# A change to a kernel

A Trainium2 kernel in Tile for eight cores. Each change is traced through the code before it is run; then its result is given, and at the end why.

## The inputs

From the reference program:

~~~python
D_MODEL = 1024
BATCH = 1
SEQ = 1024
DEPTH = 1
DEC_BATCH = 1
DEC_SEQ = 2048
PAST_LEN = 128
MIX_WIDTH = 2 * D_MODEL
W_A = MIX_WIDTH // 2
W_B = MIX_WIDTH - W_A
CHUNK = 128
A_HEADS = 4
A_HEAD_DIM = W_A // A_HEADS
B_GROUP_CH = 16
B_GROUPS = W_B // B_GROUP_CH
B_STATE = 64
N_DIR = 2
PROJ_COLS = 3 * W_A + 2 * W_B
EPS = 1e-6
DT_MIN = 1e-3
DT_MAX = 1e-1
kernel_name = "hymba_gmlp_s5_bidir_encoder"
_drawn_inputs = setup_float32
def setup_float32(seed: int = 0) -> dict:
    key = jax.random.key(0)
    ks = jax.random.split(key, 24)
    f32 = jnp.float32
    x_prompt = jax.random.normal(ks[0], (BATCH, SEQ, D_MODEL), f32)
    x_sample = jax.random.normal(ks[1], (DEC_BATCH, DEC_SEQ, D_MODEL), f32)
    norm_g = 1.0 + 0.05 * jax.random.normal(ks[2], (DEPTH, D_MODEL), f32)
    w_in = jax.random.normal(ks[3], (DEPTH, D_MODEL, PROJ_COLS), f32) * D_MODEL ** -0.5
    ln_g = 1.0 + 0.05 * jax.random.normal(ks[4], (DEPTH, W_A), f32)
    ln_b = 0.02 * jax.random.normal(ks[5], (DEPTH, W_A), f32)
    w_s = jax.random.normal(ks[6], (DEPTH, A_HEADS, CHUNK, CHUNK), f32) * CHUNK ** -0.5
    b_s = 1.0 + 0.1 * jax.random.normal(ks[7], (DEPTH, A_HEADS, CHUNK), f32)
    shp = (DEPTH, N_DIR, B_GROUPS, B_STATE)
    lam_re = -0.5 + 0.01 * jax.random.normal(ks[8], shp, f32)
    lam_im = math.pi * jnp.arange(B_STATE, dtype=f32) + 0.01 * jax.random.normal(ks[9], shp, f32)
    log_dt = jax.random.uniform(ks[10], (DEPTH, N_DIR, B_GROUPS), f32,
                                math.log(DT_MIN), math.log(DT_MAX))
    bshp = (DEPTH, N_DIR, B_GROUPS, B_STATE, B_GROUP_CH)
    b_re = jax.random.normal(ks[11], bshp, f32) * (2 * B_GROUP_CH) ** -0.5
    b_im = jax.random.normal(ks[12], bshp, f32) * (2 * B_GROUP_CH) ** -0.5
    cshp = (DEPTH, N_DIR, B_GROUPS, B_GROUP_CH, B_STATE)
    c_re = jax.random.normal(ks[13], cshp, f32) * (2 * B_STATE) ** -0.5
    c_im = jax.random.normal(ks[14], cshp, f32) * (2 * B_STATE) ** -0.5
    d_skip = jax.random.normal(ks[15], (DEPTH, W_B), f32)
    w_glu = jax.random.normal(ks[16], (DEPTH, W_B, W_B), f32) * W_B ** -0.5
    b_glu = 0.02 * jax.random.normal(ks[17], (DEPTH, W_B), f32)
    w_out = jax.random.normal(ks[18], (DEPTH, MIX_WIDTH, D_MODEL), f32) * MIX_WIDTH ** -0.5
    final_g = 1.0 + 0.05 * jax.random.normal(ks[19], (D_MODEL,), f32)
    return {"x_prompt": x_prompt, "x_sample": x_sample, "norm_g": norm_g, "w_in": w_in,
            "ln_g": ln_g, "ln_b": ln_b, "w_s": w_s, "b_s": b_s,
            "lam_re": lam_re, "lam_im": lam_im, "log_dt": log_dt,
            "b_re": b_re, "b_im": b_im, "c_re": c_re, "c_im": c_im,
            "d_skip": d_skip, "w_glu": w_glu, "b_glu": b_glu, "w_out": w_out,
            "final_g": final_g}
def setup_float32(seed=0):
    import zlib
    import numpy as np
    out = dict(_drawn_inputs(seed))
    spreads = {}
    factors = {'ln_g': 4.592,
     'ln_b': 8.0,
     'lam_re': 64.0,
     'lam_im': 38.792,
     'log_dt': 39.864,
     'b_re': 55.056,
     'b_im': 55.0,
     'c_re': 55.032,
     'c_im': 55.112,
     'b_glu': 64.0,
     'b_s': 3.395,
     'w_glu': 2.717}
    for name, (base, spread) in spreads.items():
        noise = np.random.default_rng([zlib.crc32(name.encode()), seed]).standard_normal(out[name].shape)
        drawn = base * np.exp(spread * noise) if base else spread * noise
        out[name] = __import__('jax').numpy.asarray(drawn.astype(out[name].dtype))
    for name, factor in factors.items():
        out[name] = (out[name] * factor).astype(out[name].dtype)
    return out
def setup_inputs():
    return {k: jnp.asarray(v).astype(jnp.bfloat16) for k, v in setup_float32(0).items()}
~~~

## The kernel

This version passes the check below. Parts that the changes do not touch are left out, as marked.

~~~python
import math
from concourse import bass, mybir
from concourse.masks import make_identity
from concourse.kernels.custom_comms.mesh import tile_mesh_einops_device
from concourse.kernels.custom_comms.operand import DstId, remote_transfer
from concourse.libnrt import PhysicalAddress, get_dma_mask_from_physical, logical_to_physical_core_id
BF = mybir.dt.bfloat16
F32 = mybir.dt.float32
ACT = mybir.ActivationFunctionType
ALU = mybir.AluOpType
AX = mybir.AxisListType
GROUPS = [list(range(8))]
ALL = ("core_a", "core_b", "hbm")
EPS = 1e-6
MAGIC = 12582912.0
def input_shard_spec():
    return {
        "x_prompt": (None, ALL, None),
        "x_sample": (None, ALL, None),
        "lam_re": (None, None, ALL, None),
        "lam_im": (None, None, ALL, None),
        "log_dt": (None, None, ALL),
# ... lines 23 to 28 left out
def kernel(tc, ins, outs):
    ET = mybir.EngineType
    with tc.manual_schedule(engines={ET.PE, ET.Activation, ET.SP, ET.Pool, ET.DVE}):
        build(tc, ins, outs)
def build(tc, ins, outs):
    nc = tc.nc
    P = 128
    V, G, S = nc.vector, nc.gpsimd, nc.scalar
    from contextlib import ExitStack
    with ExitStack() as es:
        wp = es.enter_context(tc.sbuf_pool(name="w", bufs=1))
        sp = es.enter_context(tc.sbuf_pool(name="s", bufs=1))
        rot = es.enter_context(tc.sbuf_pool(name="rot", bufs=2))
        ps = es.enter_context(tc.psum_pool(name="ps", bufs=1))
        dr = es.enter_context(tc.tile_pool(name="dr", bufs=1, space=bass.MemoryType.DRAM))
        def st(shape, dt=BF, name=None):
            return sp.tile(shape, dt, name=name)
        def s8(name, w=8):
            return st([P, w], F32, name=name)
        def tt(o, a, b, op, e=V):
            e.tensor_tensor(o, a, b, op=op)
        def psum(tag, shape, dt=F32, bufs=1):
            return ps.tile(shape, dt, name=tag, tag=tag, bufs=bufs)
        w_in = ins["w_in"][0, :, :].rearrange("(k p) c -> p k c", p=P)
        def load_w(name, src, c0, tag, pieces=2, e=nc.sync):
            t = wp.tile([P, 8, 1024], BF, name=name, tag=tag)
            n = 1024 // pieces
            for i in range(pieces):
                e.dma_start(out=t[:, :, n * i : n * i + n], in_=src[:, :, c0 + n * i : c0 + n * i + n])
            return t
        x_sb = sp.tile([P, 3, 1024], BF, name="x_sb", tag="XS")
        S.dma_start(out=x_sb[:, 0, :], in_=ins["x_prompt"][0, :, :])
        w_x = wp.tile([P, 8, 1024], BF, name="w_x", tag="wA")
# ... lines 62 to 65 left out
        wsn = sp.tile([P, 4, P], BF, name="wsn", tag="WSN")
# ... lines 67 to 94 left out
        w_v = wp.tile([P, 8, 1024], BF, name="w_v", tag="wC")
# ... lines 96 to 107 left out
        def rstd_of(dst, src, scale, bias, tag):
            t = rot.tile([P, 1], F32, name="rs_" + tag)
            V.tensor_scalar(t[:], src, scale, bias, op0=ALU.mult, op1=ALU.add)
            G.tensor_tensor(dst, t[:], mhalf[:], op=ALU.pow)
        hT = sp.tile([P, 8, 384], BF, name="hT", tag="T3")
# ... lines 113 to 115 left out
        def sq_x(j):
            ss = rot.tile([P, 1], F32, name="ss")
            junk = rot.tile([P, 1024], BF, name="junk", tag="ob", bufs=1)
            S.activation(junk[:], x_sb[:, j, :], ACT.Square, accum_out=ss[:])
            return ss
        def rs_x(ss):
            rs = rot.tile([P, 1], F32, name="rs")
            rstd_of(rs[:], ss[:], 1.0 / 1024, EPS, "x")
            return rs
        def nrm_x(j, rs):
            xn = rot.tile([P, 1024], BF, name="xn", tag="xn")
            V.tensor_scalar(xn[:], x_sb[:, j, :], rs[:], None, op0=ALU.mult)
            return xn
        def tr_x(j, xn):
            tp = psum("tp", [P, 8, P], BF) if j == 2 else psum("y", [P, 8, P], BF, bufs=2)
            for k in range(8):
                nc.tensor.transpose(tp[:, k, :], xn[:, k * P : (k + 1) * P], ident[:])
            return tp
        def ev_x(j, tp):
            V.tensor_tensor(
                hT[:, :, j * P : (j + 1) * P], tp[:], ng.unsqueeze(2).to_broadcast([P, 8, P]), op=ALU.mult
            )
        xb = sp.tile([P, 3, 1024], BF, name="xb", tag="T1")
        def x_b(i, j):
            pt = psum("mm", [P, 512], bufs=3)
            for k in range(8):
                nc.tensor.matmul(
                    pt[:], hT[:, k, j * P : (j + 1) * P], w_x[:, k, 512 * i : 512 * i + 512],
                    start=k == 0, stop=k == 7,
                )
            S.copy(xb[:, j, 512 * i : 512 * i + 512], pt[:])
        warm = psum("u", [P, P], F32, bufs=2)
        def warm_up(n):
            for i in range(n):
                nc.tensor.matmul(warm[:], ident[:], ident[:], start=True, stop=True)
# ... lines 151 to 199 left out
        tt(angk[:, :, 0:16], kk[:], bc(fr_[:], 16), ALU.mult)
        V.tensor_copy(angk[:, :, 16:17], fr_[:].unsqueeze(2))
        x_b(0, 0)
        tp2 = tr_x(2, xn2)
# ... lines 204 to 206 left out
        ck = st([P, 8, 17], F32, name="ck")
        V.tensor_scalar(n1k[:], angk[:], MAGIC, None, op0=ALU.add)
        V.scalar_tensor_tensor(n1k[:], n1k[:], MAGIC, angk[:], op0=ALU.subtract, op1=ALU.subtract)
        phi = s8("phi")
        V.tensor_scalar(phi[:], fr_[:], 8.0, None, op0=ALU.mult)
        V.tensor_scalar(nf[:], phi[:], MAGIC, None, op0=ALU.add)
        V.scalar_tensor_tensor(phi[:], nf[:], MAGIC, phi[:], op0=ALU.subtract, op1=ALU.subtract)
        V.tensor_scalar(phi[:, 0:4], phi[:, 0:4], -1.0, None, op0=ALU.mult)
        den, t8 = s8("den"), s8("t8")
        tt(den[:], lre, lre, ALU.mult)
        tt(t8[:], lim, lim, ALU.mult)
        tt(den[:], den[:], t8[:], ALU.add)
        V.reciprocal(den[:], den[:])
        S.activation(sk[:], n1k[:], ACT.Sin, scale=-6.2831845)
# ... lines 221 to 223 left out
        tabc = sp.tile([P, 8, 256], BF, name="tabc", tag="TC")
        tabs = sp.tile([P, 8, 256], BF, name="tabs", tag="TS")
        angt = sp.tile([P, 6, 256], F32, name="angt", tag="uT")
        angu = sp.tile([P, 2, 256], F32, name="angu", tag="yT0")
        angs = {d: angt[:, n] if n < 6 else angu[:, n - 6] for n, d in enumerate((0, 4, 1, 5, 2, 6, 3, 7))}
        rnd = {}
        def table_ang(d):
            S.mul(angs[d], kidx[:], phi[:, d : d + 1])
            rnd[d] = rot.tile([P, 256], F32, name="rnd", tag=("a1", "a2")[d // 4])
            S.activation(rnd[d][:], kidx[:], ACT.Identity, scale=phi[:, d : d + 1], bias=magic[:])
        def table_arg(d):
            V.scalar_tensor_tensor(angs[d], rnd[d][:], MAGIC, angs[d], op0=ALU.subtract, op1=ALU.subtract)
        def table_sin(d):
            S.activation(tabs[:, d, :], angs[d], ACT.Sin, scale=-6.2831845)
            S.activation(angs[d], angs[d], ACT.Sin, scale=3.1415925)
            S.activation(angs[d], angs[d], ACT.Square)
            if d % 4:
                table_cos(d, G)
        def table_cos(d, e):
            e.tensor_scalar(tabc[:, d, :], angs[d], -2.0, 1.0, op0=ALU.mult, op1=ALU.add)
        x_b(0, 1)
        table_ang(0)
        x_b(0, 2)
        cps = psum("y", [P, 2, P], BF, bufs=2)
        for i in range(2):
            nc.tensor.transpose(cps[:, i, :], cnat[:, i, :], ident[:])
        x_b(1, 0)
        xall_p = dr.tile([1024, P], BF, name="xall_p")
        xall_s = dr.tile([2048, P], BF, name="xall_s")
        tile_mesh_einops_device(
            tc, xall_p[:], xb[:, 0, :], rearrange="R p (S c) -> S (R p) c", sizes={"S": 8},
            replica_groups=GROUPS, stream="xp",
        )
        table_ang(4)
        table_ang(1)
        xk = sp.tile([P, 3, 1024], BF, name="xk", tag="T2")
        tt(ck[:], ck[:], ck[:], ALU.mult)
        h2 = s8("h2")
        V.tensor_scalar(h2[:], ck[:, :, 16], 2.0, None, op0=ALU.mult)
        V.tensor_scalar(ck[:], ck[:], -2.0, 1.0, op0=ALU.mult, op1=ALU.add)
        pr = st([P, 8, 17], F32, name="pr")
        pi = st([P, 8, 17], F32, name="pi")
        tt(pr[:], magk[:], ck[:], ALU.mult)
        tt(pi[:], magk[:], sk[:], ALU.mult)
        npi = st([P, 8, 8], F32, name="npi")
        V.tensor_scalar(npi[:], pi[:, :, 8:16], -1.0, None, op0=ALU.mult)
        cT = st([P, 2, 8, 16], F32, name="cT")
        crn = st([P, 2, 8, 16], name="crn")
        V.tensor_copy(cT[:, 0].rearrange("p x c -> p (x c)"), cps[:, 0])
        V.tensor_scalar(cT[:, 1].rearrange("p x c -> p (x c)"), cps[:, 1], -1.0, None, op0=ALU.mult)
        V.tensor_copy(crn[:], cT[:])
        nr, ni, fr, fi = s8("nr"), pi[:, :, 16], s8("fr"), s8("fi")
        V.scalar_tensor_tensor(nr[:], magk[:, :, 16], 1.0, th[:], op0=ALU.add, op1=ALU.mult)
        tt(nr[:], nr[:], ck[:, :, 16], ALU.mult)
        tt(nr[:], nr[:], h2[:], ALU.subtract)
        tt(fr[:], nr[:], lre, ALU.mult)
        tt(t8[:], ni, lim, ALU.mult)
        tt(fr[:], fr[:], t8[:], ALU.add)
        tt(fr[:], fr[:], den[:], ALU.mult)
        tt(fi[:], ni, lre, ALU.mult)
# ... lines 284 to 292 left out
        tt(tb[:], bnat[:, 0], bc(fi[:], 16), ALU.mult)
        tt(bb[:, 1], bb[:, 1], tb[:], ALU.add)
        def outer(dst, a, b_, e, pair, halves, parts=(0, 1)):
            for h in halves:
                r = slice(4 * h, 4 * h + 4)
                ar_, ai_ = (t[:, r].unsqueeze(3).to_broadcast([P, 4, 8, 16]) for t in a)
                br_, bi_ = (b_[:, i, r].unsqueeze(2).to_broadcast([P, 4, 8, 16]) for i in range(2))
                for i in parts:
                    ta, tb2 = pair()
                    e.tensor_tensor(ta, ar_, (br_, bi_)[i], op=ALU.mult)
                    e.tensor_tensor(tb2, ai_, (bi_, br_)[i], op=ALU.mult)
                    e.tensor_tensor(dst[:, i, r], ta, tb2, op=(ALU.subtract, ALU.add)[i])
        win = sp.tile([P, 2, 8, 8, 16], BF, name="win", tag="W4")
        og = sp.tile([P, 2, 4, 8, 16], F32, name="og", tag="zbT")
        pair_v = lambda: [rot.tile([P, 4, 8, 16], F32, name="ov", tag="xr")[:] for _ in range(2)]
# ... lines 308 to 323 left out
        def b_blk():
            G.memset(bblk[:], 0.0)
            for g in range(2):
                r = slice(64 * g, 64 * g + 64)
                G.tensor_copy(bblk[r, :, :, g, :], bb[r])
        tile_mesh_einops_device(
            tc, xall_s[:].rearrange("(r j p) c -> r j p c", r=8, j=2), xb[:, 1:3, :],
            rearrange="R p j (S c) -> S R j p c", sizes={"S": 8}, replica_groups=GROUPS, stream="xs",
        )
        nc.sync.dma_start(out=xk[:, 0, :], in_=xall_p[:].rearrange("(k s) c -> k (s c)", s=8))
        nc.sync.dma_start(out=w_v[:, :, 0:512], in_=w_in[:, :, 1024:1536])
        nc.sync.dma_start(out=xk[:, 1:3, :], in_=xall_s[:].rearrange("(t k s) c -> k t (s c)", t=2, s=8))
        w_zb = load_w("w_zb", w_in, 4096, "wA")
        nc.sync.dma_start(out=w_v[:, :, 512:1024], in_=w_in[:, :, 1536:2048])
        nc.sync.dma_start(out=vec2[8:9, :], in_=ins["d_skip"][:, :])
        nc.sync.dma_start(out=vec2[0:8, :], in_=ins["b_glu"][0, :].rearrange("(k p) -> k p", p=P))
        nc.sync.dma_start(out=wsn[:], in_=ins["w_s"][0, :, :, :].rearrange("h p q -> p h q"))
        lng_b = sp.tile([P, 1024], BF, name="lng_b", tag="W4")
        nc.sync.dma_start(out=lng_b[:], in_=ins["ln_g"][:, :].to_broadcast([P, 1024]))
        lnb2 = st([2, 1024], name="lnb2")
        rank2 = st([2, 4, P], name="rank2")
        G.memset(lnb2[:], 1.0)
        nc.sync.dma_start(out=lnb2[0:1, :], in_=ins["ln_b"][:, :])
        nc.sync.dma_start(out=rank2[1:2], in_=ins["b_s"][:, :, :])
        nc.sync.dma_start(out=fg_b[:], in_=ins["final_g"][:].unsqueeze(0).to_broadcast([P, 1024]))
        for g in range(2):
            nc.sync.dma_start(
                out=x_sb[64 * g : 64 * g + 64, 2, :].rearrange("p (h c) -> p h c", h=2),
                in_=ins["x_sample"][0, P : 2 * P, 512 * g : 512 * g + 512].rearrange("(h t) c -> t h c", h=2),
            )
        pair = st([P, P], F32, name="pair")
        tt(pair[:, 0:64], ident[:, 0:64], ident[:, 64:128], ALU.add, G)
        G.tensor_copy(pair[:, 64:128], pair[:, 0:64])
        fgh = []
        def load_fgh():
            t = sp.tile([P, 512], BF, name="fgh", tag="WSN")
            for g in range(2):
                nc.sync.dma_start(
                    out=t[64 * g : 64 * g + 64, :],
                    in_=ins["final_g"][512 * g : 512 * g + 512].unsqueeze(0).to_broadcast([64, 512]),
                )
            fgh.append(t)
        ones = st([P, 1], name="ones")
        G.memset(ones[:], 1.0)
        def late_vec():
            vps2 = psum("y", [P, 32], BF, bufs=2)
            nc.tensor.transpose(vps2[:, 0:9], vec2[0:9, :], ident[32:41, 32:41])
            V.tensor_scalar(vt[:, 32:40], vps2[:, 0:8], 0.5, None, op0=ALU.mult)
            V.tensor_copy(vt[:, 40:41], vps2[:, 8:9])
        outer(wout, (pr[:, :, 8:16], npi[:]), cT, G, pair_g, (1,))
# ... lines 374 to 379 left out
        def win_T(i):
            wt = psum("y", [P, 8, P], BF, bufs=2)
            for d in range(8):
                nc.tensor.transpose(wt[:, d, :], win[:, i, d].rearrange("p s c -> p (s c)"), ident[:])
            S.copy(winT[:, i], wt[:])
        kdr = dr.tile([P, 240], BF, name="kdr")
        toep = st([P, 8, P], name="toep")
        def lags():
            kps = psum("mm", [P, 240], bufs=3)
            for r in range(4):
                o = kps[32 * r : 32 * r + 32, :]
# ... lines 391 to 393 left out
                for i in range(2):
                    mm = [
                        (o[:, 0:112], lb[i], wout[:, i, 4 + r, 1:8, :].rearrange("p t c -> p (t c)")),
                        (o[:, 112:128], lb[i], crn[:, i, 4 + r, :]),
                        (o[:, 112:128], lf[i], crn[:, i, r, :]),
                        (o[:, 128:240], lf[i], wout[:, i, r, 0:7, :].rearrange("p t c -> p (t c)")),
                    ]
                    for n, (oo, l, rr) in enumerate(mm):
                        nc.tensor.matmul(
                            oo, l, rr, start=first, stop=i == 1 and n == 3,
                            skip_group_check=True, tile_position=(0, 32 * r),
                        )
# ... lines 406 to 408 left out
            V.scalar_tensor_tensor(
                kall[:, 112:128], mask16[:], dsk, kps[:, 112:128], op0=ALU.mult, op1=ALU.add
            )
            nc.sync.dma_start(out=kdr[:], in_=kall[:])
            for s in range(8):
                nc.sync.dma_start(
                    out=toep[16 * s : 16 * s + 16, :, :],
                    in_=kdr[:, 16 * (7 - s) : 16 * (7 - s) + 128].rearrange("(g c) f -> c g f", c=16),
                )
        X8 = sp.tile([P, 8, 384], BF, name="X8", tag="X8")
        xgs = {}
        def x_g(t):
            xg = xgs[t] = rot.tile([P, 8, 8, 16], BF, name="xg", tag="xn")
            S.copy(xg[:], xk[:, t, :].rearrange("k (s g c) -> k g s c", s=8, c=16))
        def x_8(t):
            tp = psum("y", [P, 8, P], BF, bufs=2)
            xg = xgs[t]
            for g in range(8):
                nc.tensor.transpose(tp[:, g, :], xg[:, g].rearrange("k s c -> k (s c)"), ident[:])
            V.tensor_copy(X8[:, :, t * P : (t + 1) * P], tp[:])
        def scan(seq, r, before_h=None):
            k0, n, c0 = ((0, 128, 2), (128, 256, 134))[seq]
            ub = rot.tile([P, 2, 2, n], BF, name="ub", tag="ub", bufs=3)
            for d in range(2):
                dp = d * 4 + r
                up = psum("u", [P, 2, 256], bufs=2)
                for g in range(2):
                    for i in range(2):
                        nc.tensor.matmul(
                            up[64 * g : 64 * g + 64, i, 0:n],
                            winT[:, i, dp, 64 * g : 64 * g + 64],
                            X8[:, 2 * r + g, k0 : k0 + n],
                            start=i == 0, stop=i == 1, skip_group_check=True, tile_position=(0, 64 * g),
                        )
                S.copy(ub[:, :, d, :], up[:, :, 0:n])
            tc_, ts_ = (t[:].rearrange("p (d r) k -> p d r k", d=2)[:, :, r, 0:n] for t in (tabc, tabs))
            a1 = rot.tile([P, 2, n], BF, name="a1", tag="a1")
            a2 = rot.tile([P, 2, n], BF, name="a2", tag="a2")
            if seq == 0 and r == 0:
                table_cos(0, V)
                table_cos(4, V)
            gg = rot.tile([P, 2, 2, n], BF, name="up_", tag="up_")
            tt(a1[:], ub[:, 0], tc_, ALU.mult)
            tt(a2[:], ub[:, 1], ts_, ALU.mult)
            tt(gg[:, 0], a1[:], a2[:], ALU.add)
            tt(a1[:], ub[:, 1], tc_, ALU.mult)
            tt(a2[:], ub[:, 0], ts_, ALU.mult)
            tt(gg[:, 1], a1[:], a2[:], ALU.subtract)
            for i in range(2):
                for d in range(2):
# ... lines 459 to 462 left out
                    V.tensor_tensor_scan(
                        o, rho[:, dp : dp + 1].to_broadcast([P, n]), o, 0.0, op0=ALU.mult, op1=ALU.add
                    )
            if before_h:
                before_h()
            for i, op in ((0, ALU.subtract), (1, ALU.add)):
                b1 = rot.tile([P, 2, n], BF, name="b1", tag="b1")
                b2 = rot.tile([P, 2, n], BF, name="b2", tag="b2")
# ... lines 471 to 475 left out
        def y_out(t):
            yp = [psum("y", [P, 4, P], bufs=2) for _ in range(2)]
            for g in range(8):
                nc.tensor.matmul(
                    yp[g % 2][:, g // 2, :], X8[:, g, t * P : (t + 1) * P], toep[:, g, :],
                    start=g < 2, stop=False, skip_group_check=True,
                )
            c0 = 2 if t == 0 else 134 + (t - 1) * P
            for r in range(4):
                for d in range(2):
                    cc = c0 - 1 if d == 0 else c0 + 1
                    for i in range(2):
                        for g in range(2):
                            rows = slice(64 * g, 64 * g + 64)
                            nc.tensor.matmul(
                                yp[g][:, r, :], hb[rows, i, d * 4 + r, cc : cc + P],
                                wout[rows, i, d * 4 + r].rearrange("p t c -> p (t c)"),
                                start=False, stop=r == 3 and d == 1 and i == 1, skip_group_check=True,
                                tile_position=(64 * g, 0),
                            )
            yk = yks[t] = rot.tile([P, 8, P], BF, name="yk", tag="yk")
# ... lines 497 to 501 left out
        def y_T(t):
            if t == 0:
                yTs[0] = sp.tile([P, 1, 1024], BF, name="yT0", tag="yT0")
            if t == 1:
                yTs[1] = sp.tile([P, 2, 1024], BF, name="yT1", tag="TC")
            yT = yTs[min(t, 1)]
            tp = psum("tp", [P, 8, P], BF)
            for s in range(8):
                nc.tensor.transpose(tp[:, s, :], yks[t][:, s, :], ident[:])
            S.mul(yT[:, max(t - 1, 0), :].rearrange("c (k s) -> c k s", s=8), tp[:].rearrange("c s k -> c k s"), 0.5)
        gyall = sp.tile([P, 3072], BF, name="gyall", tag="T2")
        gyp = gyall[:, 0:1024].rearrange("p (s f) -> p s f", s=8)
        gys = gyall[:, 1024:3072].rearrange("p (s f) -> p s f", s=8)
        def send_y(seq):
            src = yTs[seq][:].rearrange("c t f -> c (t f)")
            tile_mesh_einops_device(
                tc, (gyp, gys)[seq][:], src.rearrange("c (s f) -> c s f", s=8),
                rearrange="R P S F -> S P R F", replica_groups=GROUPS, stream=f"y{seq}",
            )
        uT = sp.tile([P, 8, 384], BF, name="uT", tag="uT")
        zT = st([P, 8, 384], name="zT")
        zbT = st([P, 8, 384], name="zbT")
        def proj_T(w, c, func, dst):
            pt = psum("mm", [P, 384], bufs=3)
            for k in range(8):
                nc.tensor.matmul(pt[:], w[:, k, c * P : (c + 1) * P], hT[:, k, :], start=k == 0, stop=k == 7)
            S.activation(dst[:, c, :], pt[:], func)
        vn = sp.tile([P, 3, 1024], BF, name="vn", tag="T1")
        gvs = {}
        def proj_v(j, i):
            if i == 0:
                gvs[j] = (
                    rot.tile([P, 1024], F32, name="gv", tag="xr"), rot.tile([P, 2, 6], F32, name="bst")
                )
            gv, bst = gvs[j]
            pt = psum("mm", [P, 512], bufs=3)
            for k in range(8):
                nc.tensor.matmul(
                    pt[:], hT[:, k, j * P : (j + 1) * P], w_v[:, k, 512 * i : 512 * i + 512],
                    start=k == 0, stop=k == 7,
                )
            S.activation(gv[:, 512 * i : 512 * i + 512], pt[:], ACT.Gelu_apprx_tanh)
            V.bn_stats(bst[:, i, :], gv[:, 512 * i : 512 * i + 512])
            if i == 1:
                mv = rot.tile([P, 2], F32, name="mv")
                V.bn_aggr(mv[:], bst[:].rearrange("p a b -> p (a b)"))
                rv = rot.tile([P, 1], F32, name="rv")
                rstd_of(rv[:], mv[:, 1:2], 1.0, EPS, "v")
                nm = rot.tile([P, 1], F32, name="nm")
                V.tensor_scalar(nm[:], mv[:, 0:1], rv[:], -1.0, op0=ALU.mult, op1=ALU.mult)
                lns[j] = gv, rv, nm
        lns = {}
        def ln_v(j):
            gv, rv, nm = lns[j]
            S.activation(gv[:], gv[:], ACT.Identity, scale=rv[:], bias=nm[:])
            G.tensor_tensor(vn[:, j, :], gv[:], lng_b[:], op=ALU.mult)
        wsT = st([P, 4, P], name="wsT")
        def spatial():
            tp = psum("tp", [P, 4, P], BF)
            for h in range(4):
                nc.tensor.transpose(tp[:, h, :], wsn[:, h, :], ident[:])
            S.copy(wsT[:], tp[:])
        def row_sums():
            rsp = psum("mm", [1, 512], bufs=3)
            nc.tensor.matmul(rsp[:], ones[:], wsT[:].rearrange("p h q -> p (h q)"), start=True, stop=True)
            S.copy(rank2[0:1], rsp[:].rearrange("o (h q) -> o h q", h=4))
        def gmlp(c, j0, j1):
            n = j1 - j0
            sv = psum("mm", [P, n * P], bufs=3)
            nc.tensor.matmul(
                sv[:].rearrange("p (j q) -> p j q", j=n), lnb2[:, c * P : (c + 1) * P],
                rank2[:, c // 2].unsqueeze(1).to_broadcast([2, n, P]),
                start=True, stop=False, skip_group_check=True,
            )
            for j in range(n):
                nc.tensor.matmul(
                    sv[:, j * P : (j + 1) * P], vn[:, j0 + j, c * P : (c + 1) * P], wsT[:, c // 2, :],
                    start=False, stop=j == n - 1, skip_group_check=True,
                )
            cols = uT[:, c, j0 * P : j1 * P]
            tt(cols, sv[:], cols, ALU.mult)
        ybT = sp.tile([P, 8, 384], BF, name="ybT", tag="T3")
        def glu_mm(seq, c, sg):
            gy, n = ((gyp, 128), (gys, 256))[seq]
            pt = psum("mm", [P, n], bufs=3)
            for k in range(8):
                nc.tensor.matmul(pt[:], wl["g"][:, k, c * P : (c + 1) * P], gy[:, k, :], start=k == 0, stop=k == 7)
            S.activation(sg, pt[:], ACT.Tanh, bias=bgl[:, c : c + 1])
        def glu_gate(seq, c0, c1, sg):
            gy, t0, t1 = ((gyp, 0, 128), (gys, 128, 384))[seq]
            yb = ybT[:, c0:c1, t0:t1]
            V.scalar_tensor_tensor(yb, sg, 1.0, gy[:, c0:c1, :], op0=ALU.add, op1=ALU.mult)
            tt(yb, yb, zbT[:, c0:c1, t0:t1], ALU.mult)
        def glu0():
            sg = rot.tile([P, 8, 128], F32, name="sg0", tag="xr")
            for c in range(8):
                glu_mm(0, c, sg[:, c, :])
            glu_gate(0, 0, 8, sg[:])
        def glu1(c):
            sg = rot.tile([P, 1, 256], F32, name="sg", tag="sg")
            glu_mm(1, c, sg[:, 0, :])
            glu_gate(1, c, c + 1, sg[:])
        def out_tile(j, between=None):
            fin = wp.tile([P, 8, 1024], BF, name="fin", tag=["wD", "wB"][j])
            with tc.collective(
                replica_groups=GROUPS, shared_outs=[fin[:]], sems=2, stream=f"o{j}"
            ) as tcc:
                ob = out_rows(j, between)
                send_to_root(tc, tcc, fin[:], ob, tcc.sems)
            for arm in tc.SwitchCoreId([mybir.EngineType.SP]):
                if arm.logical % 8 == 0:
                    if j == 0:
                        dst = outs[0][0, :, :].rearrange("(r p) d -> p r d", p=P)
                    else:
                        dst = outs[1][0, :, :].rearrange("(r j p) d -> p j r d", j=2, p=P)[:, j - 1]
                    nc.sync.dma_start(out=dst[:, 0], in_=ob[:])
                    for a, b in ((1, 4), (4, 8)):
                        nc.sync.dma_start(out=dst[:, a:b], in_=fin[:, a:b])
        def out_rows(j, between):
            xr = rot.tile([P, 1024], F32, name="xr", tag="xr")
            xf = sp.tile([P, 1024], F32, name="xf", tag="TS")
            ssh = rot.tile([P, 3], F32, name="ssh")
            cuts = (0, 512, 896, 1024)
            for i in range(3):
                h = slice(cuts[i], cuts[i + 1])
                n = cuts[i + 1] - cuts[i]
                pt = psum("mm", [P, n], bufs=3)
                for k in range(16):
                    src = uT if k < 8 else ybT
                    nc.tensor.matmul(
                        pt[:], src[:, k % 8, j * P : (j + 1) * P], w_o[k // 8][:, k % 8, h],
                        start=k == 0, stop=k == 15,
                    )
                tt(xr[:, h], pt[:], x_sb[:, j, h], ALU.add)
                junk = rot.tile([P, n], BF, name="junk2", tag="ob", bufs=1)
                S.activation(junk[:], xr[:, h], ACT.Square, accum_out=ssh[:, i : i + 1])
                tt(xf[:, h], xr[:, h], fg_b[:, h], ALU.mult, G)
                if i == 1:
                    s01 = rot.tile([P, 1], F32, name="s01")
                    tt(s01[:], ssh[:, 0:1], ssh[:, 1:2], ALU.add)
                    V.tensor_scalar(s01[:], s01[:], 1.0 / 1024, EPS, op0=ALU.mult, op1=ALU.add)
                if i < 2 and between:
                    between[i]()
            rs = rot.tile([P, 1], F32, name="rs2")
            rstd_of(rs[:], ssh[:, 2:3], 1.0 / 1024, s01[:], "o")
            ob = rot.tile([P, 1024], BF, name="ob", tag="xn")
            V.tensor_scalar(ob[:, 0:512], xf[:, 0:512], rs[:], None, op0=ALU.mult)
            V.tensor_scalar(ob[:, 512:1024], xf[:, 512:1024], rs[:], None, op0=ALU.mult)
            return ob
        def out_last():
            fin = wp.tile([P, 2, 8, 512], BF, name="fin2", tag="wD")
            xf2 = sp.tile([P, 2, 512], F32, name="xf2", tag="TS")
            obs = []
            with tc.collective(
                replica_groups=GROUPS, shared_outs=[fin[:]], sems=4, stream="o2"
            ) as tcc:
                for h in range(2):
                    obs.append(out_half(h, xf2))
                    send_to_root(tc, tcc, fin[:, h], obs[h], tcc.sems[2 * h : 2 * h + 2])
            for arm in tc.SwitchCoreId([mybir.EngineType.SP, mybir.EngineType.Activation]):
                if arm.logical % 8 == 0:
                    for h in range(2):
                        dst = outs[1][0, :, :].rearrange("(r j h t) c -> j h t r c", r=8, j=2, h=2)[1, h]
                        for a, b in ((0, 1), (1, 4), (4, 8)):
                            for g, e in enumerate((nc.sync, S)):
                                rows = slice(64 * g, 64 * g + 64)
                                src = fin[rows, h, a:b] if a else obs[h][rows].unsqueeze(1)
                                e.dma_start(out=dst[:, a:b, 512 * g : 512 * g + 512], in_=src)
        def out_half(h, xf2):
            t0 = 256 + 64 * h
            xr = rot.tile([P, 512], F32, name="xr", tag="xr")
            xf = xf2[:, h]
            ssh = rot.tile([P, 2], F32, name="ssh2")
            pss = psum("y", [P, 1], bufs=2)
            cuts = (0, 384, 512)
            for i in range(2):
                w = slice(cuts[i], cuts[i + 1])
                n = cuts[i + 1] - cuts[i]
                pt = psum("mm", [P, n], bufs=3)
                for k in range(16):
                    src = uT if k < 8 else ybT
                    for g in range(2):
                        nc.tensor.matmul(
                            pt[64 * g : 64 * g + 64, :], src[:, k % 8, t0 : t0 + 64],
                            w_o[k // 8][:, k % 8, 512 * g + w.start : 512 * g + w.stop],
                            start=k == 0, stop=k == 15, skip_group_check=True, tile_position=(0, 64 * g),
                        )
                tt(xr[:, w], pt[:], x_sb[:, 2, 512 * h + w.start : 512 * h + w.stop], ALU.add)
                junk = rot.tile([P, n], BF, name="junk2", tag="ob", bufs=1)
                S.activation(junk[:], xr[:, w], ACT.Square, accum_out=ssh[:, i : i + 1])
                tt(xf[:, w], xr[:, w], fgh[0][:, w], ALU.mult)
            for i in range(2):
                nc.tensor.matmul(pss[:], pair[:], ssh[:, i : i + 1], start=i == 0, stop=i == 1)
            rs = rot.tile([P, 1], F32, name="rs2")
            rstd_of(rs[:], pss[:], 1.0 / 1024, EPS, "o")
            ob = rot.tile([P, 512], BF, name="ob", tag="xn")
            V.tensor_scalar(ob[:, 0:256], xf[:, 0:256], rs[:], None, op0=ALU.mult)
            S.mul(ob[:, 256:512], xf[:, 256:512], rs[:])
            return ob
        dense = [lambda c=c: proj_T(w_z, c, ACT.Silu, zT) for c in range(8)]
        dense += [lambda c=c: proj_T(w_zb, c, ACT.Silu, zbT) for c in range(8)]
        dense += [lambda j=j, i=i: proj_v(j, i) for j in range(3) for i in range(2)]
        u_ = [lambda c=c: proj_T(wl["u"], c, ACT.Gelu_apprx_tanh, uT) for c in range(8)]
        dense += u_
        wo_src = ins["w_out"][0, :, :].rearrange("(k p) c -> p k c", p=P)
        w_o, wl = [], {}
        def load_ug():
            wl["u"] = load_w("w_u", w_in, 0, "wD")
            wl["g"] = load_w("w_g", ins["w_glu"][0, :, :].rearrange("(k p) c -> p k c", p=P), 0, "wB", 1)
        at = {
            2: [lambda: x_g(0)],
            3: [lambda: table_sin(1)],
            4: [lambda: win_T(0), b_blk],
            5: [lambda: win_T(1), lambda: x_8(0)],
            6: [lambda: scan(0, 0), lambda: table_sin(5)],
            7: [lambda: (table_arg(2), table_arg(6), table_ang(3)), lambda: x_g(1)],
            8: [lambda: scan(0, 1), lambda: table_sin(2), lambda: (table_ang(7), table_arg(3), table_arg(7))],
            9: [lambda: table_sin(6), lambda: x_g(2), load_ug],
            10: [lambda: x_8(1), late_vec],
            11: [lambda: scan(0, 2), lambda: table_sin(3)],
            12: [lags, lambda: x_8(2), lambda: table_sin(7)],
            13: [lambda: scan(0, 3)],
            14: [spatial],
            15: [lambda: scan(1, 0), row_sums],
            16: [lambda: w_o.append(load_w("w_o0", wo_src[:, 0:8, :], 0, "wA", 1))],
            19: [lambda: scan(1, 1, lambda: ln_v(0))],
            20: [lambda: y_out(0)],
            22: [
                lambda: y_T(0),
                lambda: send_y(0),
                lambda: scan(1, 2),
            ],
            23: [lambda: ln_v(1)],
            24: [lambda: ln_v(2)],
            25: [lambda: scan(1, 3)],
            27: [lambda: w_o.append(load_w("w_o1", wo_src[:, 8:16, :], 0, "wC", 1, S)), load_fgh],
        }
        for n, f in enumerate(dense):
            for g in at.get(n, ()):
                g()
            f()
        for c in range(8):
            tt(uT[:, c, :], uT[:, c, :], zT[:, c, :], ALU.mult)
        glu0()
        y_out(1)
        for c in range(0, 4):
            gmlp(c, 0, 1)
        y_out(2)
        y_T(1)
        for c in range(4, 8):
            gmlp(c, 0, 1)
        y_T(2)
        send_y(1)
        def gmlps(c0, c1):
            for c in range(c0, c1):
                gmlp(c, 1, 3)
        gmlps(0, 2)
        out_tile(0, [lambda: gmlps(2, 5), lambda: gmlps(5, 8)])
        for c in range(8):
            glu1(c)
        out_tile(1)
        out_last()
def rev(a):
    n = a.shape[-1]
    (ps_, pn), (s, _) = a.ap
    return bass.AP(a.tensor, a.offset + (n - 1) * s, [[ps_, pn], [-s, n]])
def send_to_root(tc, tcc, fin, ob, sems):
    for arm in tc.SwitchCoreId([mybir.EngineType.Pool]):
        rank = arm.logical % 8
        phys = [
            logical_to_physical_core_id(arm.logical - rank + r, arm.node_id_4, trn_type="TRN2")
            for r in range(8)
        ]
        masks = [get_dma_mask_from_physical(p, phys[0]) for p in phys]
        pa = PhysicalAddress.from_phys(phys[0], node_id=arm.node_id_4)
        if rank:
            tcc.remote_dma_fused(
                [
                    remote_transfer(
                        dst_ids=[DstId(rid=pa.rid, pnc=pa.pnc)],
                        dma_engine_mask=masks[rank],
                        remote_sem=sems[rank // 4].sem,
                        src=ob[:],
                        dst=fin[:, rank],
                    )
                ]
            )
        else:
            tcc.wait_entry_barrier(synchronizes=[fin])
            for h, (a, b) in enumerate(((1, 4), (4, 8))):
                tcc.wait_inc(
                    sems[h], sum(m.bit_count() for m in masks[a:b]), acquire=[fin[:, a:b]]
                )
~~~

## The check

Each version is built for the chip and then run in the instruction-level simulator with its race detector on. The run must end, and the outputs must be finite and agree with the reference within bounds. A version can fail by a data race, a semaphore race, a deadlock, NaN or inf, wrong values, a read of memory that it has not written, or a refusal by the build. The simulator fills memory that was never written with NaN and refuses most reads of bytes that still belong to an earlier tile. Tile gives a tile its slot at its first write; tiles of one tag take their slots in the order in which the code first writes them, while other ready work may be reordered; a deadlock over slots is found when the kernel is built.

## Change 1, to the kernel above

~~~diff
--- before.py
+++ after.py
@@ -601,23 +601,21 @@
             sg = rot.tile([P, 1, 256], F32, name="sg", tag="sg")
             glu_mm(1, c, sg[:, 0, :])
             glu_gate(1, c, c + 1, sg[:])
-        def out_tile(j, between=None):
-            fin = wp.tile([P, 8, 1024], BF, name="fin", tag=["wD", "wB"][j])
+        def write_rows(dst, ob, fin):
+            nc.sync.dma_start(out=dst[:, 0], in_=ob[:])
+            for a, b in ((1, 4), (4, 8)):
+                nc.sync.dma_start(out=dst[:, a:b], in_=fin[:, a:b])
+        def out_first(between):
+            fin = wp.tile([P, 8, 1024], BF, name="fin", tag="wD")
             with tc.collective(
-                replica_groups=GROUPS, shared_outs=[fin[:]], sems=2, stream=f"o{j}"
+                replica_groups=GROUPS, shared_outs=[fin[:]], sems=2, stream="o0"
             ) as tcc:
-                ob = out_rows(j, between)
-                send_to_root(tc, tcc, fin[:], ob, tcc.sems)
+                ob = out_rows(0, between)
+                send_to_root(tc, tcc, fin[:], ob[:], tcc.sems)
             for arm in tc.SwitchCoreId([mybir.EngineType.SP]):
                 if arm.logical % 8 == 0:
-                    if j == 0:
-                        dst = outs[0][0, :, :].rearrange("(r p) d -> p r d", p=P)
-                    else:
-                        dst = outs[1][0, :, :].rearrange("(r j p) d -> p j r d", j=2, p=P)[:, j - 1]
-                    nc.sync.dma_start(out=dst[:, 0], in_=ob[:])
-                    for a, b in ((1, 4), (4, 8)):
-                        nc.sync.dma_start(out=dst[:, a:b], in_=fin[:, a:b])
-        def out_rows(j, between):
+                    write_rows(outs[0][0, :, :].rearrange("(r p) d -> p r d", p=P), ob, fin)
+        def out_rows(j, between=None):
             xr = rot.tile([P, 1024], F32, name="xr", tag="xr")
             xf = sp.tile([P, 1024], F32, name="xf", tag="TS")
             ssh = rot.tile([P, 3], F32, name="ssh")
@@ -648,56 +646,72 @@
             V.tensor_scalar(ob[:, 0:512], xf[:, 0:512], rs[:], None, op0=ALU.mult)
             V.tensor_scalar(ob[:, 512:1024], xf[:, 512:1024], rs[:], None, op0=ALU.mult)
             return ob
-        def out_last():
-            fin = wp.tile([P, 2, 8, 512], BF, name="fin2", tag="wD")
-            xf2 = sp.tile([P, 2, 512], F32, name="xf2", tag="TS")
-            obs = []
+        def out_rest():
+            fin1 = wp.tile([P, 8, 1024], BF, name="fin1", tag="wB")
+            fin2 = wp.tile([P, 2, 8, 512], BF, name="fin2", tag="wD")
             with tc.collective(
-                replica_groups=GROUPS, shared_outs=[fin[:]], sems=4, stream="o2"
+                replica_groups=GROUPS, shared_outs=[fin1[:], fin2[:]], sems=6, stream="o1"
             ) as tcc:
-                for h in range(2):
-                    obs.append(out_half(h, xf2))
-                    send_to_root(tc, tcc, fin[:, h], obs[h], tcc.sems[2 * h : 2 * h + 2])
+                ob = out_rows(1)
+                send_to_root(tc, tcc, fin1[:], ob[:], tcc.sems[0:2])
+                xf2 = sp.tile([P, 2, 512], F32, name="xf2", tag="TS")
+                obs = []
+                def send_half(h):
+                    send_to_root(tc, tcc, fin2[:, h], obs[h], tcc.sems[2 + 2 * h : 4 + 2 * h])
+                out_halves(xf2, obs, send_half)
+            rows1 = outs[1][0, :, :].rearrange("(r j p) d -> p j r d", j=2, p=P)
             for arm in tc.SwitchCoreId([mybir.EngineType.SP, mybir.EngineType.Activation]):
                 if arm.logical % 8 == 0:
+                    write_rows(rows1[:, 0], ob, fin1)
                     for h in range(2):
                         dst = outs[1][0, :, :].rearrange("(r j h t) c -> j h t r c", r=8, j=2, h=2)[1, h]
                         for a, b in ((0, 1), (1, 4), (4, 8)):
                             for g, e in enumerate((nc.sync, S)):
                                 rows = slice(64 * g, 64 * g + 64)
-                                src = fin[rows, h, a:b] if a else obs[h][rows].unsqueeze(1)
+                                src = fin2[rows, h, a:b] if a else obs[h][rows].unsqueeze(1)
                                 e.dma_start(out=dst[:, a:b, 512 * g : 512 * g + 512], in_=src)
-        def out_half(h, xf2):
-            t0 = 256 + 64 * h
-            xr = rot.tile([P, 512], F32, name="xr", tag="xr")
-            xf = xf2[:, h]
-            ssh = rot.tile([P, 2], F32, name="ssh2")
-            pss = psum("y", [P, 1], bufs=2)
+        def out_halves(xf2, obs, send):
             cuts = (0, 384, 512)
-            for i in range(2):
-                w = slice(cuts[i], cuts[i + 1])
-                n = cuts[i + 1] - cuts[i]
-                pt = psum("mm", [P, n], bufs=3)
-                for k in range(16):
+            def mms(h, i, pt, ks):
+                w0, w1, t0 = cuts[i], cuts[i + 1], 256 + 64 * h
+                for k in ks:
                     src = uT if k < 8 else ybT
                     for g in range(2):
                         nc.tensor.matmul(
                             pt[64 * g : 64 * g + 64, :], src[:, k % 8, t0 : t0 + 64],
-                            w_o[k // 8][:, k % 8, 512 * g + w.start : 512 * g + w.stop],
+                            w_o[k // 8][:, k % 8, 512 * g + w0 : 512 * g + w1],
                             start=k == 0, stop=k == 15, skip_group_check=True, tile_position=(0, 64 * g),
                         )
-                tt(xr[:, w], pt[:], x_sb[:, 2, 512 * h + w.start : 512 * h + w.stop], ALU.add)
-                junk = rot.tile([P, n], BF, name="junk2", tag="ob", bufs=1)
-                S.activation(junk[:], xr[:, w], ACT.Square, accum_out=ssh[:, i : i + 1])
-                tt(xf[:, w], xr[:, w], fgh[0][:, w], ALU.mult)
-            for i in range(2):
-                nc.tensor.matmul(pss[:], pair[:], ssh[:, i : i + 1], start=i == 0, stop=i == 1)
-            rs = rot.tile([P, 1], F32, name="rs2")
-            rstd_of(rs[:], pss[:], 1.0 / 1024, EPS, "o")
-            ob = rot.tile([P, 512], BF, name="ob", tag="xn")
-            V.tensor_scalar(ob[:, 0:256], xf[:, 0:256], rs[:], None, op0=ALU.mult)
-            S.mul(ob[:, 256:512], xf[:, 256:512], rs[:])
-            return ob
+            def finish(h, ssh):
+                pss = psum("y", [P, 1], bufs=2)
+                for i in range(2):
+                    nc.tensor.matmul(pss[:], pair[:], ssh[:, i : i + 1], start=i == 0, stop=i == 1)
+                rs = rot.tile([P, 1], F32, name="rs2")
+                rstd_of(rs[:], pss[:], 1.0 / 1024, EPS, "o")
+                ob = obh[:, h]
+                V.tensor_scalar(ob[:, 0:256], xf2[:, h, 0:256], rs[:], None, op0=ALU.mult)
+                S.mul(ob[:, 256:512], xf2[:, h, 256:512], rs[:])
+                obs.append(ob)
+                send(h)
+            obh = sp.tile([P, 2, 512], BF, name="obh", tag="X8")
+            prev = None
+            for h in range(2):
+                xr = rot.tile([P, 512], F32, name="xr", tag="xr")
+                ssh = rot.tile([P, 2], F32, name="ssh2")
+                for i in range(2):
+                    w = slice(cuts[i], cuts[i + 1])
+                    n = cuts[i + 1] - cuts[i]
+                    pt = psum("mm", [P, n], bufs=3)
+                    mms(h, i, pt, range(8))
+                    if prev and i == 0:
+                        finish(*prev)
+                    mms(h, i, pt, range(8, 16))
+                    tt(xr[:, w], pt[:], x_sb[:, 2, 512 * h + w.start : 512 * h + w.stop], ALU.add)
+                    junk = rot.tile([P, n], BF, name="junk2", tag="ob", bufs=1)
+                    S.activation(junk[:], xr[:, w], ACT.Square, accum_out=ssh[:, i : i + 1])
+                    tt(xf2[:, h, w], xr[:, w], fgh[0][:, w], ALU.mult)
+                prev = h, ssh
+            finish(*prev)
         dense = [lambda c=c: proj_T(w_z, c, ACT.Silu, zT) for c in range(8)]
         dense += [lambda c=c: proj_T(w_zb, c, ACT.Silu, zbT) for c in range(8)]
         dense += [lambda j=j, i=i: proj_v(j, i) for j in range(3) for i in range(2)]
@@ -756,11 +770,10 @@
             for c in range(c0, c1):
                 gmlp(c, 1, 3)
         gmlps(0, 2)
-        out_tile(0, [lambda: gmlps(2, 5), lambda: gmlps(5, 8)])
+        out_first([lambda: gmlps(2, 5), lambda: gmlps(5, 8)])
         for c in range(8):
             glu1(c)
-        out_tile(1)
-        out_last()
+        out_rest()
 def rev(a):
     n = a.shape[-1]
     (ps_, pn), (s, _) = a.ap
@@ -781,7 +794,7 @@
                         dst_ids=[DstId(rid=pa.rid, pnc=pa.pnc)],
                         dma_engine_mask=masks[rank],
                         remote_sem=sems[rank // 4].sem,
-                        src=ob[:],
+                        src=ob,
                         dst=fin[:, rank],
                     )
                 ]
~~~

### Trace

**Step 1. The hunks.**
- `out_tile` becomes `write_rows` (three SP DMAs) plus `out_first`. `fin` is in tag wD, stream "o0" has 2 semaphores, and `ob[:]` is passed on.
- `out_rows` gets `between=None`.
- `out_last` becomes `out_rest`. One collective "o1" holds `fin1` (wB) and `fin2` (wD) with `sems=6`; `xf2` (TS) is declared after `out_rows(1)`. The write-out of `fin1` moves after both halves.
- `out_half` becomes `out_halves`. It splits k into 0..7 and 8..15, puts the tail of half 0 inside the matmuls of half 1, and replaces two "xn" tiles by `obh` (tag X8).
- The calls at the end become `out_first`, `glu1`, `out_rest`.
- `send_to_root` takes `src=ob` in place of `src=ob[:]`.

**Step 2. Names and shapes.**
`out_first` and `out_rest` pass `ob[:]`, a [128,1024] access pattern, to `dst=fin[:, rank]`, which is [128,1024] in `fin` and `fin1`. For the halves, `ob = obh[:, h]` is [128,512] and `fin2[:, h]` is [128,8,512], so `[:, rank]` is [128,512].

`obs[h][rows].unsqueeze(1)` is [64,1,512], and `dst[:, 0:1, 512g:512g+512]` is the same shape. `rows1[:, 0]` is p, r, d for j=0, the old `[:, j - 1]` with j=1. `write_rows` receives the tile `ob` and slices it there.

`finish` uses `obh` before its line in the text, but its first call comes inside the loop, after `obh = sp.tile(...)`. `send_half(0)` reads `obs[0]`, which `obs.append(ob)` has just added. No name is unbound.

**Step 3. Tag wD and wB.**
wD holds `w_u`, then `fin` of o0, then `fin2`. Could a remote core write `fin2` while the root still copies `fin` out? The root's SP DMAs that read `fin` are written in `out_first`, before `out_rest` opens its collective, and `fin2[:]` is listed in `shared_outs`, so its slot follows those reads; the root calls `wait_entry_barrier(synchronizes=[fin])`. The entry now comes earlier, at the start of tile 1 rather than after it.

Does that earlier entry make a cycle? It needs the SP DMAs of o0, which need the root's `wait_inc` on o0, which needs the other cores' sends of o0. All of these lie before `out_rest` on every queue. No edge leads back.

wB holds `w_g`, then `fin1`. The last reader is `glu1(7)` through `wl["g"]`, written before `out_rest()`. The slot is free then; this was also the point at which o1 opened before.

**Step 4. Semaphores of o1.**
Tile 1 takes `tcc.sems[0:2]`. For h=0 the slice is `2 : 4`, for h=1 it is `4 : 6`; six in all. Rank 1 increments element 0 of each pair, rank 4 and rank 7 element 1. The root waits for masks[1:4] on the first and masks[4:8] on the second, with `acquire` on exactly those rows.

Can tile 1's wait be met by a half's increment? No semaphore appears in two pairs, so no. The entry wait is now called three times in one collective where two halves shared one before; each names its own part, and the one entry covers both outputs. Whether the builder counts these calls is not printed; the old `out_last` already called it once per piece with different pieces, so the third differs only in naming the other tile in `shared_outs`.

**Step 5. Order on Pool.**
All engines are manually scheduled, so a queue keeps written order. On the root, Pool runs the `xf` products, the pow of tile 1, the waits for tile 1, the pow of half 0, the waits for half 0, the pow of half 1, and the waits for half 1. On rank 3 each wait is a send.

Does rank 3's send need something from the root after the root's wait? Only the entry, which does not depend on these waits. Rank 3's sends come in the same order as the root's waits. The Pool chain ends.

**Step 6. The interleaving in `out_halves`.**
- h=0, i=0: `pt` A, k 0..7, `prev` is None, then k 8..15; `xr`, `junk`, `xf2[:, 0, 0:384]` follow.
- h=0, i=1: `pt` B, columns 384..512.
- h=1, i=0: `pt` C, k 0..7, then `finish(0, ssh0)`, then k 8..15.
- h=1, i=1: `pt` D reuses A's slot of the three; A was read by the add in h=0.

At `finish(0)`, PE waits for both columns of `ssh0`, written by ACT in h=0. DVE's work for h=0 is earlier on its queue. DVE then waits for `pss` and Pool's pow, neither needing C's completion. ACT's `S.mul` waits for `rs`, then goes on to h=1's Square. No engine waits on work behind itself.

**Step 7. PSUM.**
Does the `pss` group with `start` harm the half-finished C? The Trainium skill's PSUM page says a clearing matmul clears only its own 2 KiB bank. `pss` is tag "y", `pt` is tag "mm", and two live tiles do not share a bank. In C, g=0 writes partitions 0..63 and g=1 partitions 64..127: different quadrants, each with its own `start=k == 0`, and k=8 does not restart. Sum preserved. The reader of `pss` is DVE, alone in that bank after PE stops.

**Step 8. `ssh`, `xr`, `rs`.**
`ssh` of h=1 is a second tile named "ssh2" in a pool with two buffers; the first is read by `finish(0)` before h=1's Square writes the second. "xr" also has two slots. "rs2" is used four times over two slots, each consumed by its own scalings. The `rs` of half 0 is read by DVE and ACT, and half 1 takes tile 1's slot afterwards. Closed.

**Step 9. `obh` in X8.**
X8 was 8·384·2 = 6144 bytes; `obh` is 2048, so no growth. The last read of `X8` is in `y_out(2)`, on PE, well before. `tt`-style writes to `obh[:, 1]` may meet the send still reading `obh[:, 0]`: bytes 1024..2047 against 0..1023, disjoint. DVE writes columns 0..255 and ACT 256..511, so all 512 are written before the send. Even if the tracker took the whole tile, half 1 would only wait for a send that does not depend on it.

**Step 10. `xf2` in TS.**
`xf` of tile 1 takes the slot first by write; `xf2` is first written in h=0, after the two scalings that make `ob`. 4096 bytes each. Columns 0..384 and 384..512 of each half are written on DVE before `finish` reads 0:256 and 256:512; ACT's read crosses engines and is a tracked dependency. Closed.

**Step 11. The late write-out.**
`fin1` and `ob` stay live until the final switch. `ob` is in "xn" with two slots, and after it no "xn" tile is made, because `obh` replaced them. Nothing overwrites wB. SP writes the j=0 rows of `outs[1]`, and the halves write the j=1 rows: disjoint. The `fin1` rows were acquired by the waits in step 5.

**Step 12. Weighing.**
No fault was found. The riskiest new access is the remote write into `fin2`, whose collective now opens while o0's copy-out of wD may still run; `shared_outs=[fin1[:], fin2[:]]` with the entry wait closes it. What remains is the builder's treatment of two shared outputs and six semaphores in one collective, which the printed lines do not show. The version is expected to pass.

Verdict before the run: it passes the check (chance of passing: 85 in 100).

### Result

The version passed the check.

## Why change 1 passed

A near version deadlocked:

~~~text
concourse.bass_interp.DeadlockException: Deadlock detected!
Tile ob_4249 (needed by I-4251, InstActivation from kernel.py::693) is waiting for a slot of tag 'xn' of pool 'rot' (bufs=2); all of that tag's slots are held by ob_2794, ob_3541.
If the tiles on a line above must be live at the same time, raise bufs= for their tag or give some of them another tag.
Core 0, ins I-4252, BassTileSwitchBlock from kernel.py::781 deadlocked waiting for instruction I-4251, InstActivation from kernel.py::693 to complete in instruction I-4252
[cut]
~~~

From that version to this one:

~~~diff
--- before.py
+++ after.py
@@ -612,5 +612,5 @@
             ) as tcc:
                 ob = out_rows(0, between)
-                send_to_root(tc, tcc, fin[:], ob, tcc.sems)
+                send_to_root(tc, tcc, fin[:], ob[:], tcc.sems)
             for arm in tc.SwitchCoreId([mybir.EngineType.SP]):
                 if arm.logical % 8 == 0:
@@ -654,5 +654,5 @@
             ) as tcc:
                 ob = out_rows(1)
-                send_to_root(tc, tcc, fin1[:], ob, tcc.sems[0:2])
+                send_to_root(tc, tcc, fin1[:], ob[:], tcc.sems[0:2])
                 xf2 = sp.tile([P, 2, 512], F32, name="xf2", tag="TS")
                 obs = []
@@ -689,9 +689,10 @@
                 rs = rot.tile([P, 1], F32, name="rs2")
                 rstd_of(rs[:], pss[:], 1.0 / 1024, EPS, "o")
-                ob = rot.tile([P, 512], BF, name="ob", tag="xn")
+                ob = obh[:, h]
                 V.tensor_scalar(ob[:, 0:256], xf2[:, h, 0:256], rs[:], None, op0=ALU.mult)
                 S.mul(ob[:, 256:512], xf2[:, h, 256:512], rs[:])
                 obs.append(ob)
                 send(h)
+            obh = sp.tile([P, 2, 512], BF, name="obh", tag="X8")
             prev = None
             for h in range(2):
@@ -794,5 +795,5 @@
                         dma_engine_mask=masks[rank],
                         remote_sem=sems[rank // 4].sem,
-                        src=ob[:],
+                        src=ob,
                         dst=fin[:, rank],
                     )
~~~

The easiest place to break is the lifetime of tile 1's `ob`. `out_rest` now calls `write_rows(rows1[:, 0], ob, fin1)` only after both halves are sent, and the same closing switch reads `obs[h]` for both halves. Three output buffers are therefore live together: tile 1's `ob` and two half rows. Tag "xn" of `rot` has two slots.

The line that keeps it right is `obh = sp.tile([P, 2, 512], BF, name="obh", tag="X8")`, with `ob = obh[:, h]`. Both halves leave "xn" for one tile in a tag whose last reads, in `y_out(2)`, are over, and tile 1 keeps its slot.

The near version had `ob = rot.tile([P, 512], BF, name="ob", tag="xn")` there. Its message names ob_4249, needed by I-4251, with both slots held by ob_2794 and ob_3541; line 693 is the `S.mul` of `finish`, and half 0 could still take the slot of tile 0's `ob`, whose last reads are in `out_first`, so these are half 1 waiting on tile 1 and half 0. The holders' last readers stand after the send I-4252, which waits for I-4251, so no slot can come free. The rule comes from the message and the stated slot behaviour: tiles of one tag that must be live together cannot outnumber its `bufs`.

The earlier kernel kept two slots sufficient because `out_tile(1)` wrote its `ob` out before `out_last` made the halves' tiles.

On a chip. No chip run of this version is shown, and a pass in the simulator leaves that open.

The trace in hindsight. The forecast was right. Step 11 decided it: `ob` stays live to the final switch, and "after it no "xn" tile is made, because `obh` replaced them". Step 9 closed the new tag. Step 12 ranked the remote write into `fin2` as riskiest, not this lifetime.

Step 5 is false in "Pool runs the `xf` products, the pow of tile 1, the waits for tile 1": by default `tcc.wait_inc` executes nothing and holds no engine. It makes later accesses of `fin[:, a:b]` wait for the count, so the root's chain on Pool in step 5 has no such waits.

The result settles the doubt in steps 4 and 12: the builder takes two shared outputs and six semaphores in one collective.

To carry over. When a write-out is moved behind later work, count the tiles of its tag that must stay live until that write-out, and compare the count with the tag's `bufs`.
